# A change to a kernel

A Trainium2 kernel in raw Bass. Each change is traced through the code before it is run; then its result is given, and at the end why.

## The inputs

From the reference program:

~~~python
D_MODEL = 1024
BATCH = 1
SEQ = 256
DEPTH = 1
CHUNK = 64
N_META = 16
Q_BLOCK = 128
ROPE_THETA = 10000.0
NORM_EPS = 1e-6
NEG_INF = -1e30
FOX_HEADS = 8
FOX_HEAD_DIM = 64
DSA_HEADS = 8
Q_RANK = 256
KV_RANK = 128
QK_NOPE_DIM = 64
QK_ROPE_DIM = 32
V_HEAD_DIM = 64
IDX_HEADS = 4
IDX_HEAD_DIM = 64
IDX_ROPE_DIM = 32
IDX_TOPK_MAX = 256
N_EXPERTS = 32
TOP_K = 4
D_EXPERT = D_MODEL
SWIGLU_ALPHA = 1.702
SWIGLU_LIMIT = 7.0
EXPERT_BLOCK = 128
FOX_WIDTH = FOX_HEADS * FOX_HEAD_DIM
DSA_WIDTH = DSA_HEADS * V_HEAD_DIM
IN_SPLITS = (FOX_WIDTH, FOX_WIDTH, FOX_WIDTH, FOX_HEADS, Q_RANK, KV_RANK, QK_ROPE_DIM, IDX_HEAD_DIM, IDX_HEADS, D_MODEL, D_MODEL)
D_IN = sum(IN_SPLITS)
kernel_name = 'hybrid_fox_dsa_moe_meta_layer'
_drawn_inputs = setup_inputs
def setup_inputs(seed: int = 0) -> dict:
    key = jax.random.key(seed)
    ks = jax.random.split(key, 24)
    f32 = jnp.float32
    L = DEPTH
    def nrm(k, shape, scale):
        return jax.random.normal(k, shape, f32) * scale
    def gain(k, shape):
        return 1.0 + 0.02 * jax.random.normal(k, shape, f32)
    return {
        'x': nrm(ks[0], (BATCH, SEQ, D_MODEL), 1.0),
        'meta_tokens': nrm(ks[1], (N_META, D_MODEL), 1.0),
        'norm_mix_g': gain(ks[2], (L, D_MODEL)),
        'w_in': nrm(ks[3], (L, D_MODEL, D_IN), D_MODEL ** -0.5),
        'b_forget': nrm(ks[4], (L, FOX_HEADS), 0.1),
        'q_norm_g': gain(ks[5], (L, Q_RANK)),
        'w_uq': nrm(ks[6], (L, Q_RANK, DSA_HEADS * (QK_NOPE_DIM + QK_ROPE_DIM)), Q_RANK ** -0.5),
        'kv_norm_g': gain(ks[7], (L, KV_RANK)),
        'w_uk': nrm(ks[8], (L, DSA_HEADS, QK_NOPE_DIM, KV_RANK), KV_RANK ** -0.5),
        'w_uv': nrm(ks[9], (L, DSA_HEADS, KV_RANK, V_HEAD_DIM), KV_RANK ** -0.5),
        'w_qidx': nrm(ks[10], (L, Q_RANK, IDX_HEADS * IDX_HEAD_DIM), Q_RANK ** -0.5),
        'kidx_ln_g': gain(ks[11], (L, IDX_HEAD_DIM)),
        'kidx_ln_b': nrm(ks[12], (L, IDX_HEAD_DIM), 0.02),
        'w_branch_a': nrm(ks[13], (L, FOX_WIDTH, D_MODEL), FOX_WIDTH ** -0.5),
        'w_branch_b': nrm(ks[14], (L, DSA_WIDTH, D_MODEL), DSA_WIDTH ** -0.5),
        'w_out': nrm(ks[15], (L, D_MODEL, D_MODEL), D_MODEL ** -0.5),
        'norm_ffn_g': gain(ks[16], (L, D_MODEL)),
        'w_router': nrm(ks[17], (L, D_MODEL, N_EXPERTS), D_MODEL ** -0.5),
        'b_router': nrm(ks[18], (L, N_EXPERTS), 0.01),
        'w_gate_up': nrm(ks[19], (L, N_EXPERTS, D_MODEL, 2 * D_EXPERT), D_MODEL ** -0.5),
        'b_gate_up': nrm(ks[20], (L, N_EXPERTS, 2 * D_EXPERT), 0.01),
        'w_down': nrm(ks[21], (L, N_EXPERTS, D_EXPERT, D_MODEL), D_EXPERT ** -0.5),
        'b_down': nrm(ks[22], (L, N_EXPERTS, D_MODEL), 0.01),
        'norm_final_g': gain(ks[23], (D_MODEL,)),
    }
def setup_inputs(seed=0):
    import zlib
    import numpy as np
    out = dict(_drawn_inputs(seed))
    spreads = {}
    factors = {'kv_norm_g': 3.241, 'b_gate_up': 8.0, 'b_down': 8.0, 'norm_final_g': 2.904}
    for name, (base, spread) in spreads.items():
        noise = np.random.default_rng([zlib.crc32(name.encode()), seed]).standard_normal(out[name].shape)
        drawn = base * np.exp(spread * noise) if base else spread * noise
        out[name] = jnp.asarray(drawn.astype(out[name].dtype))
    for name, factor in factors.items():
        out[name] = (out[name] * factor).astype(out[name].dtype)
    return out
~~~

## The kernel

This version passes the check below. Parts that the changes do not touch are left out, as marked.

~~~python
import concourse.bass as bass
from concourse import mybir
from contextlib import ExitStack
P = 128
D = 1024
SEQ = 256
META = 16
KEYS = META + SEQ
CH = D // P
HEADS = 8
HD = 64
NOPE, ROPE = 64, 32
QK = NOPE + ROPE
QRANK, KVRANK = 256, 128
IH, ID = 4, 64
TOPK_SEL = 64
EXPERTS, TOPK = 32, 4
ARENA = 32352
CAP = 64
PAIRS = EXPERTS // 2
RCOLS = EXPERTS + 2
EPS = 1e-6
# ... lines 23 to 26 left out
MID = 8 + QRANK + KVRANK + ROPE + ID + IH
# ... lines 28 to 31 left out
TILES = [(P, META), (P, META + P), (META, 0)]
WIDTH = [META + P, META + 2 * P]
K_ID, K_LT, K_ONE, K_FM, K_CM, K_IOTA, K_COS, K_SIN = 0, 128, 256, 384, 656, 928, 992, 1040
K_THR = 1088
KCOLS = 1092
# ... lines 37 to 39 left out
GU_ROWS = 4
DN_ROWS = 2 * GU_ROWS
EWIDTH = GU_ROWS * 2 * D
ESLOT = 2 * NSLOT * SLOT // EWIDTH
GU_LOADS = CH // GU_ROWS
EXPERT_LOADS = GU_LOADS + 1
# ... lines 46 to 48 left out
QWIDTH = EWIDTH // QUARTERS
UNROLL = 2
TURN_LOADS = 2 * UNROLL * EXPERT_LOADS
TURN_USES = TURN_LOADS // ESLOT
# ... lines 53 to 59 stand in the diff
KEPT_EXPERT = 2 * UNROLL * KEPT_TURN + 1
# ... lines 61 to 65 left out
BIAS_TURN = KEPT_TURN + 1
# ... lines 67 to 69 left out
V_MIX, V_FFN, V_Q, V_KV, V_ROWS = 0, 8, 16, 18, 19
# ... lines 71 to 105 left out
def build(nc, x, meta, w_in, b_forget, w_uq, w_uk, w_uv, w_qidx, kln_g, kln_b, w_a, w_b, w_out,
# ... lines 107 to 114 left out
    with ctx:
        def sb(name, cols, dt=f32):
            return ctx.enter_context(nc.sbuf_tensor(name, [P, cols], dt))
        def sem(name):
            return ctx.enter_context(nc.semaphore(name))
        ring = sb("ring", NSLOT * SLOT)
        kst = sb("kst", KCOLS)
        h1 = sb("h1", 2 * D)
        vT = sb("vT", V_ROWS)
# ... lines 124 to 127 left out
        st = sb("st", 64)
# ... lines 129 to 136 left out
        def take(n):
            at[0] += n
            assert at[0] <= ARENA, at[0]
            return arena[:, at[0] - n:at[0]]
# ... lines 141 to 197 left out
        prm = [late[:, 512 + n * P:512 + (n + 1) * P] for n in range(2)]
# ... lines 199 to 205 stand in the diff
        braw = [hT[32 * n:32 * n + EXPERTS, D:2 * D] for n in (1, 2)]
# ... lines 207 to 212 left out
        xg = squares.rearrange("p (c j) -> p c j", c=CH)
        pick = take(2 * P).rearrange("p (t j) -> p t j", t=2)
        pickg = take(4 * CAP).rearrange("p (e t j) -> p e t j", e=2, t=2)
# ... lines 216 to 224 left out
        bdn = arena[0:EXPERTS, kept_at[at_merged]:kept_at[at_merged] + D]
# ... lines 226 to 232 stand in the diff
        gfin = more[:, 3 * D:4 * D]
        ident = kst[:, K_ID:K_ID + P]
# ... lines 235 to 238 left out
        iota = kst[:, K_IOTA:K_IOTA + CAP]
        thr = kst[:, K_THR:K_THR + SEQ // CAP]
        cos = kst[:, K_COS:K_COS + 48].rearrange("p (t n) -> p t n", t=3)
        sin = kst[:, K_SIN:K_SIN + 48].rearrange("p (t n) -> p t n", t=3)
        psum = ctx.enter_context(nc.psum_tensor("psum", [P, 8 * 512], f32))
# ... lines 244 to 249 stand in the diff
        s_vec2 = sem("latent_vectors_loaded")
        s_idn = sem("identity_loaded")
        s_kst = sem("constants_loaded")
        s_bias = sem("biases_loaded")
        s_mixw = sem("small_mixer_weights_loaded")
        s_btf = sem("biases_transposed")
        s_bT = sem("biases_in_sbuf")
# ... lines 257 to 300 left out
        s_hss = sem("h_squares_summed")
# ... lines 302 to 308 stand in the diff
        s_rank = sem("ranks_counted")
# ... lines 310 to 313 left out
        s_np = sem("pass_count_ready")
# ... lines 315 to 322 stand in the diff
        s_pick = sem("pick_ready")
        s_pkg = sem("gated_picks_ready")
        s_gath = sem("pair_gathered")
        s_xg0 = sem("first_quarter_of_first_gather_in_sbuf")
        s_xg = sem("gathered_in_sbuf")
        s_pgf = sem("gated_pick_transposed")
        s_pgt = sem("gated_pick_in_sbuf")
        s_glu = sem("glu_clamped")
        s_lin = sem("features_of_odd_expert_out_of_psum")
        s_low = sem("features_of_even_expert_out_of_psum")
# ... lines 333 to 347 stand in the diff
        s_ach = sem("scalar_step")
# ... lines 349 to 367 left out
        def cols(first, n):
            return slice(first, first + n) if isinstance(first, int) else bass.ds(first, n)
        def strided(row, c, j):
            return row.rearrange("q (b p j) -> q b j p", p=P, j=j)[:, c // j, c % j, :]
        def slot(n):
            return ring[:, (n % NSLOT) * SLOT:(n % NSLOT + 1) * SLOT]
        def eslot(k):
            home, n = divmod(k % ESLOT, ESLOT // 2)
            return (ring if home else more)[:, n * EWIDTH:(n + 1) * EWIDTH]
# ... lines 377 to 390 left out
        def _(sp):
# ... lines 392 to 548 left out
                    whole_pass(b)
# ... lines 550 to 557 stand in the diff
# ... lines 558 to 563 left out
            for dst, src in ((bfor, b_forget), (klng, kln_g), (klnb, kln_b), (brt, b_router)):
                pool.dma_start(dst[:], src.broadcast_to([P, dst.shape[1]])).then_inc(s_late, 16)
            pool.dma_start(kst[:, P:KCOLS], consts[:, P:KCOLS]).then_inc(s_kst, 16)
# ... lines 567 to 583 left out
        def _(sc):
# ... lines 585 to 679 left out
            for i, (b, t, h) in enumerate(ITEMS):
# ... lines 681 to 684 left out
                sc.activation(pr[:, i % 3, 0:w], sm[:, i % 3, 0:w], ACT.Exp, scale=-1.0,
                              bias=st[:, 16 + i % 3:17 + i % 3],
                              accum_out=rk[:, i:i + 1]).then_inc(s_exp, 1)
# ... lines 688 to 695 left out
# ... lines 696 to 710 stand in the diff
                              bias=st[:, 24 + t:25 + t]).then_inc(s_rex, 1)
            sc.wait_ge(s_np, 1)
            n_pass = sc.value_load(npi[0:1, 0:1], min_val=1, max_val=SEQ // CAP)
            def rows_out(tb, o, home, read=None):
                slot_done(sc, tb, o)
                if read is not None:
                    sc.wait_ge(s_act, read)
                sc.activation(gl.rearrange("q (b j p) -> q b j p", p=P, j=DN_ROWS),
                              banks(home, home + 2).rearrange("q (b p j) -> q b j p", p=P, j=DN_ROWS),
                              ACT.Copy).then_inc(s_gl, 1)
# ... lines 721 to 755 stand in the diff
                              ACT.Copy).then_inc(s_bT, 1)
                sigmoid(b * EXPERTS)
# ... lines 758 to 762 left out
                sc.activation(gT, bank[1][0:EXPERTS, 0:2 * P], ACT.Copy).then_inc(s_gT, 1)
# ... lines 764 to 767 left out
                tb = sc.snap(b * TURNS + (TURNS - 1))
                expert_pair(tb, 0, False)
# ... lines 770 to 787 stand in the diff
# ... lines 788 to 792 left out
            def scaled(dst, src, vec, cols):
                return v.tensor_tensor(dst, src, vec.unsqueeze(2).broadcast_to([P] + cols), ALU.mult)
# ... lines 795 to 824 left out
            def scaled_features(t):
                rows, col = TILES[t]
                wait_emptied(dve, ("xT", t, 1))
                dve.wait_ge(s_rb, t + 1)
# ... lines 829 to 834 stand in the diff
                          job_bank("vec")[:, V_FFN:V_Q].rearrange("p (j b) -> p b j", j=GU_ROWS))
            empty_end(v.tensor_copy(vT[:, 0:V_FFN], job_bank("vec")[:, 0:V_FFN]), "vec")
# ... lines 837 to 976 left out
            for m in range(4):
# ... lines 978 to 986 left out
# ... lines 987 to 1009 stand in the diff
            msk = rk[:, 192:256]
            def add_projected(t, n):
                name = ("out", t, n)
                wait_filled(dve, name)
                dst = h1[:, t * D + 512 * n:t * D + 512 * (n + 1)]
                empty_end(v.tensor_tensor(dst, dst, job_bank(name), ALU.add), name)
            def features_out(t, n):
                name = ("hT", t, n)
                wait_filled(dve, name)
                src = job_bank(name).rearrange("p (c k) -> p c k", c=4)
# ... lines 1020 to 1027 stand in the diff
                dve.wait_ge(s_hri, t + 1)
            def choose(t):
# ... lines 1030 to 1039 left out
                v.tensor_scalar(st[:, 24 + t:25 + t], m8[:, 0:1], -1.0, None, ALU.mult).then_inc(s_rmx, 1)
            def rank_tile(t):
                dve.wait_ge(s_rank, t + 1)
# ... lines 1043 to 1049 stand in the diff
            add_projected(1, 0)
# ... lines 1051 to 1063 left out
            v.tensor_copy(npi[:], st[:, 49:50]).then_inc(s_np, 1)
            dve.wait_ge(s_np, 1)
            n_pass = dve.value_load(npi[0:1, 0:1], min_val=1, max_val=SEQ // CAP)
            bias = biasT[:].rearrange("p (m e) -> p m e", e=EXPERTS)
            STEPS, FIRST_STEPS = 3, 1 + 4 + 4
            TURN_STEPS = 2 * UNROLL * STEPS
            PASS_STEPS = FIRST_STEPS + (EXPERTS - 1) * STEPS + 1
            def gate_weights(mlink, b):
                dve.wait_ge(s_rex, 2)
# ... lines 1073 to 1075 left out
                mlink(v.tensor_tensor(gt3, ex.rearrange("p (t e) -> p t e", t=2),
# ... lines 1077 to 1082 stand in the diff
                    step[0] += 1
# ... lines 1084 to 1098 stand in the diff
                    return v.tensor_tensor(dst.rearrange("p (m j) -> p m j", m=8), src,
                                           bias[:, m:m + 8, cols(e, 1)].broadcast_to([P, 8, CAP]), ALU.add)
                dve.wait_ge(s_tf, x + 1)
                mlink(with_bias(glu, rows[:, :, 0:CAP], 0))
                if read is None:
                    mlink(with_bias(lin, rows[:, :, CAP:2 * CAP], 8))
                else:
                    with_bias(lin, rows[:, :, CAP:2 * CAP], 8).then_inc(read, 1)
                v.tensor_scalar(glu, glu, 7.0, None, ALU.min).then_inc(s_glu, 1)
                if read is not None:
                    dve.wait_ge(read, count)
                mlink(v.tensor_scalar(lin, lin, 7.0, -7.0, ALU.min, ALU.max))
            def activated(mlink, x, glu=glu):
# ... lines 1112 to 1176 stand in the diff
                    mlink = expert_steps(dve.snap(b * PASS_STEPS + j * TURN_STEPS + FIRST_STEPS))
                    for u in range(UNROLL):
                        expert_pair(mlink, tb, u, j, False)
                j = TURNS - 1
# ... lines 1181 to 1197 stand in the diff
            tr = nc.tensor.transpose
            def loaded(n):
                pe.wait_ge(slot_loaded[n % NSLOT], 16 * (n // NSLOT + 1))
            def used(last, n):
                last.then_inc(wide_used[n % ESLOT], 1)
# ... lines 1203 to 1511 left out
            def route(t, n):
                wait_emptied(pe, ("hT", t, n))
                wrv = wr[:].rearrange("p (c e) -> p c e", c=CH)
                for c in range(4 * n, 4 * n + 4):
                    ins = mm(bank[7 - t][:, 0:EXPERTS], hT[:, c, t * P:(t + 1) * P], wrv[:, c, :],
# ... lines 1517 to 1531 stand in the diff
            for t in range(2):
# ... lines 1533 to 1562 left out
            residual_features(1, 1)
# ... lines 1564 to 1570 stand in the diff
            mm(rb[:, 96:128], ltri, mk[1], start=False, stop=False)
            mm(rb[:, 128:160], ones, mk[1], start=False, stop=True).then_inc(s_rank, 1)
# ... lines 1573 to 1585 stand in the diff
                    ins = tr(bank[home + m // 4][:, (m % 4) * P:(m % 4 + 1) * P], gl[:, m * P:(m + 1) * P], ident)
                ins.then_inc(s_tf, 1)
            def arrived(tb, o):
                idx = GU_LOADS + o
# ... lines 1590 to 1593 left out
# ... lines 1594 to 1616 stand in the diff
                    if is_kept and kept == 0 and j == KEPT_FROM[0]:
                        pe.wait_ge(s_kept, kept_loads[0])
                    for n in range(2):
                        for h in range(2):
                            part = w[:, h * D + n * 512:h * D + (n + 1) * 512]
                            if is_kept:
                                piece = kept_at[KEPT_BASE[kept] + (j - KEPT_FROM[kept]) * 4 + 2 * h + n]
# ... lines 1624 to 1644 stand in the diff
                else:
                    arrived(tb, o)
                idx = GU_LOADS + o
# ... lines 1648 to 1692 stand in the diff
# ... lines 1693 to 1695 left out
                elif left == 0 and q == QUARTERS - 1:
                    pe.wait_ge(s_seventh, ahead[0])
                elif q < QUARTERS - 1:
                    pe.wait_ge(quarter_loaded[left, q], ahead[0])
                else:
                    pe.wait_ge(wide_loaded[idx % ESLOT], b * (16 * PASS_USES) + 16 * PASS_USES)
            def end_down(idx, b, c0, c1, home, rows):
                for c in range(c0, c1):
                    end_part(idx, c, CH, b)
                    ins = down_chunk(c, eslot(idx)[:, c * D:(c + 1) * D], c == 0, c == CH - 1, home, rows)
                    if c % 2 == 1:
                        used(ins, idx)
            def last_pair(tb, b):
                u = UNROLL - 1
# ... lines 1710 to 1761 stand in the diff
                    expert_pair(tb, u, False, u)
                for t in range(2):
# ... lines 1764 to 1777 stand in the diff
                        expert_pair(tb, u)
# ... lines 1779 to 1787 stand in the diff
# ... lines 1788 to 1797 left out
    half = ROPE // 2
    inv = (np.float32(10000.0) ** (-np.arange(half, dtype=np.float32) / np.float32(half))).astype(np.float32)
    for t, (rows, col) in enumerate(TILES):
# ... lines 1801 to 1826 left out
~~~

## The check

Each version is built for the chip and then run in the instruction-level simulator with its race detector on. The run must end, and the outputs must be finite and agree with the reference within bounds. A version can fail by a data race, a semaphore race, a deadlock, NaN or inf, wrong values, a read of memory that it has not written, or a refusal by the build. The simulator fills memory that was never written with NaN and refuses most reads of bytes that still belong to an earlier tile. The race detector takes semaphore waits and drains, with what follows from them, as order. Queue order serves between TensorE's matmuls and transposes, except in the row-tile case below; on another engine it does not order a compute instruction's write after an earlier compute instruction's read, whatever the distance. It also counts as data races, when nothing orders them, two engines on one PSUM bank and 32-partition quadrant, reads included; two matmuls from different row tiles of one tiling mode into one bank and quadrant; and two Pool instructions in which different Q7 cores both read or both write the same 16 partitions, the cores being counted from each operand's start partition. A wait on an engine's compute instruction covers its earlier compute instructions. Most reads of SBUF or PSUM bytes last written under another tensor's name are refused, padding included.

## Change 1, to the kernel above

~~~diff
--- before.py
+++ after.py
@@ -53,7 +53,7 @@
 TURNS = PAIRS // UNROLL
 KEPT_TURN = 5
 PIECE = 512
-KEPT_FROM = (1, 2)
+KEPT_FROM = (1, 1)
 KEPT_PIECES = [(GU_ROWS - j) * 2 * D // PIECE for j in KEPT_FROM]
 KEPT_BASE = (KEPT_PIECES[1], 0)
 KEPT_LOADS = 5
@@ -199,7 +199,6 @@
         pM = [late[0:META, 1024 * n:1024 * n + 2 * SEQ].rearrange("p (u k) -> p u k", u=2) for n in range(2)]
         logf = logf.rearrange("p (a n) -> p a n", a=4)
         at[0] = 0
-        hs = take(2 * D).rearrange("p (t n) -> p t n", t=2)
         hT = take(2 * D)
         gl, glu, lin = hT[:, 0:D], hT[:, D:D + 512], hT[:, D + 512:2 * D]
         sg = gl[:, 0:512]
@@ -226,7 +225,10 @@
         pickgT = wr[:]
         glu_end, pickgT_end = squares[:, 0:512], squares[:, 512:512 + 2 * P]
         gT = kst[0:EXPERTS, K_LT:K_LT + 2 * P]
+        ident_once = kst[:, K_ONE:K_ONE + P]
         yr = kst[:, K_FM:K_FM + 512]
+        unused = yr
+        zeros, eps = st[:, 40:42], st[:, 62:63]
         OUT_COLS = (slice(0, 256), slice(256, D))
         fin = more[:, 0:2 * D].rearrange("p (t n) -> p t n", t=2)
         spare = more[:, 2 * D:3 * D]
@@ -244,6 +246,9 @@
         bank = [psum[:, n * 512:(n + 1) * 512] for n in range(8)]
         def banks(a, b):
             return psum[:, a * 512:b * 512]
+        ODD, EVEN, SUMS = 0, 2, 4
+        def total(t):
+            return banks(SUMS + 2 * t, SUMS + 2 * t + 2)
         s_x = [sem(f"x_tile{t}_loaded") for t in range(3)]
         s_first = sem("first_half_of_first_weights_loaded")
         s_vec = sem("feature_vectors_loaded")
@@ -302,7 +307,6 @@
         s_hms = sem("h_mean_square_ready")
         s_hsd = sem("h_deviation_ready")
         s_hri = sem("h_scale_ready")
-        s_hs = sem("h_scaled")
         s_three = sem("third_quarter_of_projection_done")
         s_half = sem("first_half_of_projection_done")
         s_rt = sem("router_products_ready")
@@ -315,8 +319,6 @@
         s_bdn = sem("down_biases_loaded")
         s_gzf = sem("gates_transposed")
         s_gT = sem("gates_by_expert_in_sbuf")
-        s_bm = sem("gated_down_biases_ready")
-        s_ba = [sem(f"down_biases_of_tile{t}_added") for t in range(2)]
         s_gl = sem("gate_up_rows_in_sbuf")
         s_tf = sem("gate_up_transposed")
         s_pick0 = sem("first_pick_ready")
@@ -333,15 +335,13 @@
         s_sig = sem("sigmoid_ready")
         s_act = sem("activation_ready")
         s_y = sem("down_rows_in_sbuf")
-        s_sc = sem("rows_scattered")
-        s_acc = [sem(f"rows_of_tile{t}_added") for t in range(2)]
+        s_sum = [sem(f"rows_of_tile{t}_complete_in_psum") for t in range(2)]
+        s_begun = sem("pass_begun")
         s_fss = sem("final_squares_summed")
-        s_fms = sem("final_mean_square_ready")
         s_fsd = sem("final_deviation_ready")
         s_fri = sem("final_scale_ready")
-        s_bank = sem("first_bank_of_tile_holds_last_rows")
-        s_fg = sem("rows_of_tile1_times_gain")
-        s_fin = sem("output_rows_of_tile0_ready")
+        s_fg = sem("rows_of_tile0_times_gain")
+        s_fin0 = sem("output_rows_of_tile0_ready")
         s_fin1 = sem("output_rows_of_tile1_ready")
         s_out = sem("output_stored")
         s_dch = sem("vector_step")
@@ -550,8 +550,8 @@
             sp.wait_ge(wide_used[0], n_pass * (QUARTERS * PASS_USES))
             sp.dma_start(gfin, norm_final_g.rearrange("(a n) -> a n", a=1).broadcast_to([P, D])).then_inc(s_gfin, 16)
             for n, col in enumerate(OUT_COLS):
-                sp.wait_ge(s_fin, n + 1)
-                sp.dma_start(out[0, 0:P, col], fin[:, 0, col]).then_inc(s_out, 16)
+                sp.wait_ge(s_fin1, n + 1)
+                sp.dma_start(out[0, P:2 * P, col], fin[:, 1, col]).then_inc(s_out, 16)
             sp.wait_ge(s_out, 64)
         @block.gpsimd
         def _(pool):
@@ -696,15 +696,14 @@
             sc.activation(st[:, 60:61], st[:, 61:62], ACT.Sqrt)
             for t in range(2):
                 for n in range(2):
+                    k = 2 * t + n
                     wait_emptied(sc, ("out", t, n))
-                sc.activation(hs[:, t, :], h1[:, t * D:(t + 1) * D], ACT.Square,
-                              accum_out=st[:, 20 + t:21 + t]).then_inc(s_hss, 1)
+                    sc.activation(unused, h1[:, 512 * k:512 * (k + 1)], ACT.Square,
+                                  accum_out=st[:, 36 + k:37 + k]).then_inc(s_hss, 1)
+                    sc.wait_ge(s_hss, k + 1)
                 sc.wait_ge(s_hms, t + 1)
-                sc.activation(st[:, 22 + t:23 + t], st[:, 22 + t:23 + t], ACT.Sqrt).then_inc(s_hsd, 1)
-                sc.wait_ge(s_hri, t + 1)
-                sc.activation(hs[:, t, :].rearrange("q (b j p) -> q b j p", p=P, j=GU_ROWS),
-                              h1[:, t * D:(t + 1) * D].rearrange("q (b p j) -> q b j p", p=P, j=GU_ROWS),
-                              ACT.Copy, scale=st[:, 22 + t:23 + t]).then_inc(s_hs, 1)
+                sc.activation(st[:, 22 + t:23 + t], st[:, 22 + t:23 + t], ACT.Sqrt, scale=1.0 / D,
+                              bias=eps).then_inc(s_hsd, 1)
             for t in range(2):
                 sc.wait_ge(s_rmx, t + 1)
                 sc.activation(rk[:, 64 + 32 * t:96 + 32 * t], rk[:, 32 * t:32 * t + 32], ACT.Exp,
@@ -721,35 +720,39 @@
             def sigmoid(x, src=glu):
                 sc.wait_ge(s_glu, x + 1)
                 sc.activation(sg, src, ACT.Sigmoid, scale=1.702).then_inc(s_sig, 1)
-            def pick_out(x, home, dst=pickgT):
-                sc.wait_ge(s_pgf, x + 1)
-                sc.activation(dst[0:CAP, :], bank[home][0:CAP, 0:2 * P], ACT.Copy)
-                sc.activation(dst[CAP:2 * CAP, :], bank[home][0:CAP, 0:2 * P], ACT.Copy).then_inc(s_pgt, 1)
+            def pick_out(home, col=0, dst=pickgT):
+                src = bank[home][0:CAP, col:col + 2 * P]
+                sc.activation(dst[0:CAP, :], src, ACT.Copy)
+                sc.activation(dst[CAP:2 * CAP, :], src, ACT.Copy).then_inc(s_pgt, 1)
             def down_out(tb, o, home):
                 slot_done(sc, tb, o)
                 sc.activation(yr, bank[home], ACT.Copy).then_inc(s_y, 1)
             def expert_pair(tb, u, last):
                 a = tb * (2 * UNROLL) + 2 * u
                 o = 2 * EXPERT_LOADS * u
-                rows_out(tb, o + 1, 2, a + 1)
-                pick_out(a, 7)
+                rows_out(tb, o + 1, ODD, a + 1)
                 if last:
-                    pick_out(a + 1, 6, pickgT_end)
+                    sc.wait_ge(s_pgf, a + 2)
+                    pick_out(EVEN + 1)
+                    pick_out(EVEN + 1, 2 * P, pickgT_end)
                     sigmoid(a + 1, glu_end)
-                    down_out(tb, o + 2, 1)
-                    down_out(tb, o + 3, 0)
+                    down_out(tb, o + 2, EVEN)
+                    down_out(tb, o + 3, ODD)
                     return
-                down_out(tb, o + 2, 1)
+                sc.wait_ge(s_pgf, a + 1)
+                pick_out(EVEN + 1)
+                down_out(tb, o + 2, EVEN)
                 sigmoid(a + 1)
-                rows_out(tb, o + 4, 2, a + 2)
-                pick_out(a + 1, 7)
-                down_out(tb, o + 5, 1)
+                rows_out(tb, o + 4, EVEN, a + 2)
+                sc.wait_ge(s_pgf, a + 2)
+                pick_out(ODD + 1)
+                down_out(tb, o + 5, ODD)
                 sigmoid(a + 2)
             with sc.Fori(0, n_pass) as b:
-                sc.wait_ge(s_low, b * PAIRS + 1)
+                sc.wait_ge(s_begun, b + 1)
                 for n in range(2):
                     sc.dma_start(braw[n], b_gu[0, :, n * D:(n + 1) * D]).then_inc(s_bias, 16)
-                rows_out(sc.snap(b * TURNS), -1, 6)
+                rows_out(sc.snap(b * TURNS), -1, EVEN)
                 sc.wait_ge(s_btf, b + 1)
                 sc.activation(biasT[:].rearrange("p (h n) -> p h n", h=2),
                               banks(0, 2).rearrange("p (h n) -> p h n", h=2)[:, :, 0:CH * EXPERTS],
@@ -770,18 +773,16 @@
                 expert_pair(tb, 1, True)
             sc.activation(st[:, 60:61], st[:, 61:62], ACT.Sqrt)
             for t in range(2):
-                sc.wait_ge(s_acc[t], n_pass * EXPERTS)
-                sc.activation(spare, h1[:, t * D:(t + 1) * D], ACT.Square,
-                              accum_out=st[:, 28 + t:29 + t]).then_inc(s_fss, 1)
+                sc.wait_ge(s_sum[t], n_pass)
+                sc.activation(spare, total(t), ACT.Square, accum_out=st[:, 28 + t:29 + t]).then_inc(s_fss, 1)
                 sc.wait_ge(s_fss, t + 1)
-            sc.wait_ge(s_fms, 1)
-            sc.activation(st[:, 30:32], st[:, 30:32], ACT.Sqrt).then_inc(s_fsd, 1)
+            sc.activation(st[:, 30:32], st[:, 28:30], ACT.Sqrt, scale=1.0 / D, bias=eps).then_inc(s_fsd, 1)
             sc.wait_ge(s_fri, 1)
             sc.wait_ge(s_fg, 1)
             for n, col in enumerate(OUT_COLS):
-                sc.activation(fin[:, 1, col], fin[:, 1, col], ACT.Copy, scale=st[:, 31:32]).then_inc(s_fin1, 1)
-                sc.wait_ge(s_fin1, n + 1)
-                sc.dma_start(out[0, P:2 * P, col], fin[:, 1, col]).then_inc(s_out, 16)
+                sc.activation(fin[:, 0, col], fin[:, 0, col], ACT.Copy, scale=st[:, 30:31]).then_inc(s_fin0, 1)
+                sc.wait_ge(s_fin0, n + 1)
+                sc.dma_start(out[0, 0:P, col], fin[:, 0, col]).then_inc(s_out, 16)
         @block.vector
         def _(dve):
             v = nc.vector
@@ -829,6 +830,8 @@
                 v.tensor_tensor(xnT[:, :, col:col + rows], xr[:, :, t * P:(t + 1) * P],
                                 bank[7 - t][:, 0:P].unsqueeze(1).broadcast_to([P, CH, P]), ALU.mult).then_inc(s_xn, 1)
             dve.wait_ge(s_clear, 1)
+            v.memset(zeros, 0.0)
+            v.memset(eps, EPS)
             input_scale(0)
             wait_filled(dve, "vec")
             v.tensor_copy(vT[:, V_FFN:V_Q].rearrange("p (b j) -> p b j", j=GU_ROWS),
@@ -987,23 +990,23 @@
                 v.tensor_tensor(a, a, b_, ALU.add).then_inc(s_mg, 1)
             rk3 = rank[:].rearrange("p (t e) -> p t e", t=2)
             gt3 = gates[:].rearrange("p (t e) -> p t e", t=2)
-            def pick_tile(t, col):
-                return v.tensor_tensor(pick[:, t, :].rearrange("p (e j) -> p e j", e=2),
-                                       iota.unsqueeze(1).broadcast_to([P, 2, CAP]),
-                                       rk3[:, t, col].unsqueeze(2).broadcast_to([P, 2, CAP]), ALU.is_equal)
-            def pick_pair(col):
-                pick_tile(0, col)
-                return pick_tile(1, col)
+            def pick_tile(t, first):
+                for e in range(2):
+                    ins = v.tensor_scalar(pick[:, t, e * CAP:(e + 1) * CAP], iota, rk3[:, t, cols(first + e, 1)],
+                                          st[:, 22 + t:23 + t], ALU.is_equal, ALU.mult)
+                return ins
+            def pick_pair(first):
+                pick_tile(0, first)
+                return pick_tile(1, first)
             def gathered_first(n):
                 dve.wait_ge(s_gath, n * 2 + 1)
                 for k in range(2):
                     scaled(xg[:, 2 * k:2 * k + 2, :], bank[0][:, 256 * k:256 * (k + 1)].rearrange("p (c j) -> p c j", c=2),
                            vT[:, V_FFN + 2 * k:V_FFN + 2 * k + 2], [2, P]).then_inc(s_xg if k else s_xg0, 1)
-            def gathered(n, first=0):
-                for k in range(first, 2):
-                    dve.wait_ge(s_gath, n * 2 + (k + 1))
-                    scaled(xg[:, 4 * k:4 * k + 4, :], bank[k].rearrange("p (c j) -> p c j", c=4),
-                           vT[:, V_FFN + 4 * k:V_FFN + 4 * k + 4], [4, P]).then_inc(s_xg, 1)
+            def gathered(n, k, home):
+                dve.wait_ge(s_gath, n * 2 + (k + 1))
+                scaled(xg[:, 4 * k:4 * k + 4, :], bank[home].rearrange("p (c j) -> p c j", c=4),
+                       vT[:, V_FFN + 4 * k:V_FFN + 4 * k + 4], [4, P]).then_inc(s_xg, 1)
             lg = rk[:, 0:64].rearrange("p (t e) -> p t e", t=2)
             ex = rk[:, 64:128]
             wk = rk[:, 128:192]
@@ -1020,8 +1023,8 @@
                 empty_end(scaled(hT[:, 4 * n:4 * n + 4, t * P:(t + 1) * P], src,
                                  vT[:, V_FFN + 4 * n:V_FFN + 4 * n + 4], [4, P]), name)
             def row_scale(t):
-                dve.wait_ge(s_hss, t + 1)
-                v.tensor_scalar(st[:, 22 + t:23 + t], st[:, 20 + t:21 + t], 1.0 / D, EPS, ALU.mult,
+                dve.wait_ge(s_hss, 2 * t + 2)
+                v.tensor_tensor(st[:, 22 + t:23 + t], st[:, 36 + 2 * t:37 + 2 * t], st[:, 37 + 2 * t:38 + 2 * t],
                                 ALU.add).then_inc(s_hms, 1)
                 dve.wait_ge(s_hsd, t + 1)
                 v.reciprocal(st[:, 22 + t:23 + t], st[:, 22 + t:23 + t]).then_inc(s_hri, 1)
@@ -1043,7 +1046,7 @@
                 v.scalar_tensor_tensor(rk3[:, t, 0:EXPERTS], bank[7][:, 64 + 32 * t:96 + 32 * t], RANK0,
                                        msk[:, 32 * t:32 * t + 32], ALU.add, ALU.mult).then_inc(s_rkt, 1)
                 dve.wait_ge(s_rkt, t + 1)
-                pick_tile(t, slice(0, 2)).then_inc(s_pick0, 1)
+                pick_tile(t, 0).then_inc(s_pick0, 1)
             add_projected(0, 0)
             add_projected(0, 1)
             features_out(0, 0)
@@ -1077,6 +1080,7 @@
                                       st[:, 26:28].unsqueeze(2).broadcast_to([P, 2, EXPERTS]), ALU.mult))
                 dve.wait_ge(s_bT, b + 1)
                 v.tensor_scalar(gz, gt3, st[:, 50:51], None, ALU.mult)
+                v.tensor_scalar(ident_once, ident, st[:, 50:51], None, ALU.mult)
             def expert_steps(first):
                 step = [0]
                 def mlink(ins):
@@ -1084,15 +1088,13 @@
                     ins.then_inc(s_moe, 1)
                     dve.wait_ge(s_moe, first + step[0])
                 return mlink
-            def picks(mlink, g, pair):
+            def picks(g, pair):
                 for e in range(2):
                     for t in range(2):
-                        ins = v.tensor_tensor(pickg[:, e, t, :], pick[:, t, e * CAP:(e + 1) * CAP],
-                                              gt3[:, t, cols(pair + e, 1)].broadcast_to([P, CAP]), ALU.mult)
+                        ins = v.tensor_scalar(pickg[:, e, t, :], iota, rk3[:, t, cols(pair + e, 1)],
+                                              gt3[:, t, cols(pair + e, 1)], ALU.is_equal, ALU.mult)
                 ins.then_inc(s_pkg, 1)
-                dve.wait_ge(s_pkg, g + 1)
-                pick_pair(cols(pair + 2, 2)).then_inc(s_pick, 1)
-                dve.wait_ge(s_pick, g + 1)
+                pick_pair(pair + 2).then_inc(s_pick, 1)
             def clamped(mlink, x, e, home, read=None, count=None, glu=glu):
                 rows = banks(home, home + 2).rearrange("p (m j) -> p m j", m=8)
                 def with_bias(dst, src, m):
@@ -1112,65 +1114,37 @@
                 dve.wait_ge(s_sig, x + 1)
                 mlink(v.scalar_tensor_tensor(lin, lin, 1.0, glu, ALU.add, ALU.mult))
                 v.tensor_tensor(glu, lin, sg, ALU.mult).then_inc(s_act, 1)
-            def add_rows(x):
-                for t in range(2):
-                    dve.wait_ge(s_sc, x * 2 + (t + 1))
-                    half = h1[:, t * D:(t + 1) * D]
-                    v.tensor_tensor(half, half, banks(4 + 2 * t, 6 + 2 * t), ALU.add).then_inc(s_acc[t], 1)
-                for t in range(2):
-                    dve.wait_ge(s_acc[t], x + 1)
-            def add_last_rows(x, b):
-                for t in range(2):
-                    for n in range(2):
-                        if n == 0:
-                            dve.wait_ge(s_bank, b * 2 + (t + 1))
-                        else:
-                            dve.wait_ge(s_sc, x * 2 + (t + 1))
-                        part = h1[:, t * D + n * 512:t * D + (n + 1) * 512]
-                        ins = v.tensor_tensor(part, part, bank[4 + 2 * t + n], ALU.add)
-                    ins.then_inc(s_acc[t], 1)
-                for t in range(2):
-                    dve.wait_ge(s_acc[t], x + 1)
-            def expert_pair(mlink, tb, u, j, last, b=None):
+            def expert_pair(mlink, tb, u, j, last):
                 g = tb * UNROLL + u
                 x = tb * (2 * UNROLL) + 2 * u
                 pair = j * (2 * UNROLL) + 2 * u
-                picks(mlink, g, pair)
+                picks(g, pair)
                 if last:
-                    clamped(mlink, x + 1, pair + 1, 4, s_lin, g + 1, glu_end)
+                    clamped(mlink, x + 1, pair + 1, ODD, s_lin, g + 1, glu_end)
                     activated(mlink, x + 1, glu_end)
                     mlink(v.tensor_scalar(rank[:], rank[:], -float(CAP), None, ALU.add))
-                    add_rows(x)
-                    add_last_rows(x + 1, b)
                     return
-                gathered(g + 1)
-                add_rows(x)
-                clamped(mlink, x + 1, pair + 1, 4, s_lin, g + 1)
+                gathered(g + 1, 0, EVEN)
+                gathered(g + 1, 1, ODD)
+                clamped(mlink, x + 1, pair + 1, ODD, s_lin, g + 1)
                 activated(mlink, x + 1)
-                clamped(mlink, x + 2, pair + 2, 2, s_low, g + 2)
-                add_rows(x + 1)
+                clamped(mlink, x + 2, pair + 2, EVEN, s_low, g + 2)
                 activated(mlink, x + 2)
             with dve.Fori(0, n_pass) as b:
                 gathered_first(b * PAIRS)
-                gathered(b * PAIRS, 1)
+                gathered(b * PAIRS, 1, 1)
                 mlink = expert_steps(dve.snap(b * PASS_STEPS))
-                v.memset(st[:, 51:52], 0.0).then_inc(s_low, 1)
+                v.memset(st[:, 51:52], 0.0).then_inc(s_begun, 1)
                 mlink(v.tensor_scalar(rk3[:, :, EXPERTS:RCOLS], rk3[:, :, 0:2], -float(CAP), None, ALU.add))
                 gate_weights(mlink, b)
                 x = b * EXPERTS
-                clamped(mlink, x, 0, 4)
+                clamped(mlink, x, 0, EVEN, s_low, b * PAIRS + 1)
                 activated(mlink, x)
                 with dve.Fori(0, BIAS_TURN) as j:
                     tb = dve.snap(b * TURNS + j)
                     mlink = expert_steps(dve.snap(b * PASS_STEPS + j * TURN_STEPS + FIRST_STEPS))
                     for u in range(UNROLL):
                         expert_pair(mlink, tb, u, j, False)
-                for t in range(2):
-                    dve.wait_ge(s_bm, b * 2 + (t + 1))
-                    half = h1[:, t * D:(t + 1) * D]
-                    v.tensor_tensor(half, half, banks(4 + 2 * t, 6 + 2 * t), ALU.add).then_inc(s_ba[t], 1)
-                for t in range(2):
-                    dve.wait_ge(s_ba[t], b + 1)
                 v.memset(st[:, 50:51], 0.0)
                 with dve.Fori(BIAS_TURN, TURNS - 1) as j:
                     tb = dve.snap(b * TURNS + j)
@@ -1181,17 +1155,16 @@
                 tb = dve.snap(b * TURNS + j)
                 mlink = expert_steps(dve.snap(b * PASS_STEPS + j * TURN_STEPS + FIRST_STEPS))
                 expert_pair(mlink, tb, 0, j, False)
-                expert_pair(mlink, tb, 1, j, True, b)
+                expert_pair(mlink, tb, 1, j, True)
             dve.wait_ge(s_gfin, 16)
-            v.tensor_tensor(fin[:, 1, :], h1[:, D:2 * D], gfin, ALU.mult).then_inc(s_fg, 1)
-            dve.wait_ge(s_fss, 2)
-            v.tensor_scalar(st[:, 30:32], st[:, 28:30], 1.0 / D, EPS, ALU.mult, ALU.add).then_inc(s_fms, 1)
+            dve.wait_ge(s_fss, 1)
+            v.tensor_tensor(fin[:, 0, :], total(0), gfin, ALU.mult).then_inc(s_fg, 1)
             dve.wait_ge(s_fsd, 1)
             v.reciprocal(st[:, 30:32], st[:, 30:32]).then_inc(s_fri, 1)
             dve.wait_ge(s_fri, 1)
             for col in OUT_COLS:
-                v.scalar_tensor_tensor(fin[:, 0, col], h1[:, col], st[:, 30:31], gfin[:, col],
-                                       ALU.mult, ALU.mult).then_inc(s_fin, 1)
+                v.scalar_tensor_tensor(fin[:, 1, col], total(1)[:, col], st[:, 31:32], gfin[:, col],
+                                       ALU.mult, ALU.mult).then_inc(s_fin1, 1)
         @block.tensor
         def _(pe):
             mm = nc.tensor.matmul
@@ -1517,15 +1490,17 @@
                              start=c == 0, stop=c == CH - 1)
                 if n == 1:
                     ins.then_inc(s_rt, 1)
-            def gather(k):
+            def tokens_of(t, c):
+                return strided(h1[:, t * D:(t + 1) * D], c, GU_ROWS)
+            def gather(k, home):
                 for c in range(4):
                     for t in range(2):
-                        ins = mm(bank[k][:, c * P:(c + 1) * P], hs[:, t, (4 * k + c) * P:(4 * k + c + 1) * P],
+                        ins = mm(bank[home][:, c * P:(c + 1) * P], tokens_of(t, 4 * k + c),
                                  pick[:, t, :], start=t == 0, stop=t == 1)
                 ins.then_inc(s_gath, 1)
             def gather_first(t, k):
                 for c in range(4):
-                    ins = mm(bank[k][:, c * P:(c + 1) * P], hs[:, t, (4 * k + c) * P:(4 * k + c + 1) * P],
+                    ins = mm(bank[k][:, c * P:(c + 1) * P], tokens_of(t, 4 * k + c),
                              pick[:, t, :], start=t == 0 and c == 0, stop=t == 1 and c == 3)
                 if t == 1:
                     ins.then_inc(s_gath, 1)
@@ -1564,7 +1539,6 @@
             route(1, 0)
             route(1, 1)
             pe.wait_ge(s_pick0, 1)
-            pe.wait_ge(s_hs, 1)
             wait_emptied(pe, last_jobs[0])
             gather_first(0, 0)
             pe.wait_ge(s_mask, 2)
@@ -1573,13 +1547,14 @@
             wait_emptied(pe, last_jobs[1])
             gather_first(0, 1)
             pe.wait_ge(s_pick0, 2)
-            pe.wait_ge(s_hs, 2)
             gather_first(1, 0)
             pe.wait_ge(s_np, 1)
             n_pass = pe.value_load(npi[0:1, 0:1], min_val=1, max_val=SEQ // CAP)
             gather_first(1, 1)
             for n in range(2, ROT):
                 wait_emptied(pe, last_jobs[n])
+            for n in range(4):
+                mm(bank[SUMS + n][:, 0:2], ident, zeros, start=True, stop=True)
             def features(x, home):
                 pe.wait_ge(s_gl, x + 1)
                 for m in range(CH):
@@ -1594,23 +1569,20 @@
             def first_half(o):
                 left = PASS_LOADS - 1 - (TURNS - 1) * TURN_LOADS - GU_LOADS - o
                 pe.wait_ge(half_loaded[left], ahead[0])
-            def gate_up(tb, o, e, home, fresh, between, before_end, kept=None, ending=False,
-                        first_pass_rows=None):
+            def gate_up(tb, o, e, home, kept=None, ending=False, first_rows=None, first_whole=None):
                 for c in range(CH):
                     k, j = divmod(c, GU_ROWS)
-                    if c == 0 and first_pass_rows is not None:
-                        pe.wait_ge(s_xg0, first_pass_rows)
-                    elif c == (2 if first_pass_rows is not None else 0) or c == 4:
-                        if fresh is not None:
-                            pe.wait_ge(s_xg, fresh + (c // 4 + 1))
+                    if first_rows is not None:
+                        if c == 0:
+                            pe.wait_ge(s_xg0, first_rows)
+                        elif c == 2 or c == 4:
+                            pe.wait_ge(s_xg, first_whole + c // 4 + 1)
                     if ending and j == 0:
                         first_half(o + k)
                     if j == (GU_ROWS // 2 if ending else 0):
                         arrived(tb, o + k)
                         if o + k == GU_LOADS - 1 and e == 1:
                             pe.wait_ge(s_ahead, ahead[1])
-                    if c == CH - 1:
-                        before_end()
                     idx = GU_LOADS + o + k
                     w = eslot(idx)[:, 2 * j * D:2 * (j + 1) * D]
                     is_kept = kept is not None and k == 1 and j >= KEPT_FROM[kept]
@@ -1624,21 +1596,19 @@
                                 part = arena[:, piece:piece + PIECE]
                             ins = mm(bank[home + n][h * CAP:(h + 1) * CAP, :], xg[:, c, e * CAP:(e + 1) * CAP],
                                      part, start=c == 0, stop=c == CH - 1)
-                        if c == n == 0 and first_pass_rows is not None:
+                        if c == n == 0 and first_rows is not None:
                             ins.then_inc(s_eighth, 1)
                     used(ins, idx)
-                    if c == 3 and between is not None:
-                        between()
-            def pick_rows(x, e, home=7):
+            def pick_rows(e, home, col=0):
                 for t in range(2):
-                    ins = tr(bank[home][0:CAP, t * P:(t + 1) * P], pickg[:, e, t, :], ident)
+                    ins = tr(bank[home][0:CAP, col + t * P:col + (t + 1) * P], pickg[:, e, t, :], ident)
                 ins.then_inc(s_pgf, 1)
-            def down_chunk(c, w, first, last, home=1, rows=glu):
+            def down_chunk(c, w, first, last, home, rows=glu):
                 for n in range(2):
                     ins = mm(bank[home][n * CAP:(n + 1) * CAP, :], rows[:, c * CAP:(c + 1) * CAP],
                              w[:, n * 512:(n + 1) * 512], start=first, stop=last)
                 return ins
-            def down(tb, o, x, ending=False):
+            def down(tb, o, x, home, ending=False):
                 pe.wait_ge(s_act, x + 1)
                 if ending:
                     first_half(o)
@@ -1648,45 +1618,43 @@
                 for c in range(CH):
                     if ending and c == CH // 2:
                         arrived(tb, o)
-                    ins = down_chunk(c, eslot(idx)[:, c * D:(c + 1) * D], c == 0, c == CH - 1)
+                    ins = down_chunk(c, eslot(idx)[:, c * D:(c + 1) * D], c == 0, c == CH - 1, home)
                     if c % 2 == 1:
                         used(ins, idx)
-            def scatter(x, picked=pickgT, each_bank=False):
+            def add_to_sum(t, n, rows, values):
+                return mm(bank[SUMS + 2 * t + n], rows, values, start=False, stop=False, skip_group_check=True)
+            def scatter(x, picked=pickgT, complete=False):
                 pe.wait_ge(s_pgt, x + 1)
                 pe.wait_ge(s_y, x + 1)
                 for t in range(2):
                     for n in range(2):
-                        ins = mm(bank[4 + 2 * t + n], picked[n * CAP:(n + 1) * CAP, t * P:(t + 1) * P],
-                                 yr[n * CAP:(n + 1) * CAP, :], start=True, stop=True)
-                        if each_bank and n == 0:
-                            ins.then_inc(s_bank, 1)
-                    ins.then_inc(s_sc, 1)
+                        ins = add_to_sum(t, n, picked[n * CAP:(n + 1) * CAP, t * P:(t + 1) * P],
+                                         yr[n * CAP:(n + 1) * CAP, :])
+                    if complete:
+                        ins.then_inc(s_sum[t], 1)
             ahead, passes, kept_loads = [None, None], [None], [None]
             def expert_pair(tb, u, ending=False, kept=None):
                 g = tb * UNROLL + u
                 x = tb * (2 * UNROLL) + 2 * u
                 o = 2 * EXPERT_LOADS * u
-                def odd_features():
-                    pe.wait_ge(s_acc[0], x + 1)
-                    features(x + 1, 4)
-                def even_gates():
-                    pe.wait_ge(s_pkg, g + 1)
-                def even_rows_added():
-                    for t in range(2):
-                        pe.wait_ge(s_acc[t], x + 1)
+                gate_up(tb, o, 1, ODD, kept, ending)
                 pe.wait_ge(s_low, g + 1)
-                gate_up(tb, o, 1, 2, None, None, even_gates, kept, ending)
-                pick_rows(x, 0)
-                down(tb, o + 2, x, ending)
                 pe.wait_ge(s_pick, g + 1)
-                gather(0)
-                pe.wait_ge(s_y, x + 1)
-                gather(1)
+                gather(0, EVEN)
+                pe.wait_ge(s_gl, x + 2)
+                gather(1, ODD)
+                pe.wait_ge(s_pkg, g + 1)
+                pick_rows(0, EVEN + 1)
+                pe.wait_ge(s_xg, g * 2 + 3)
+                down(tb, o + 2, x, EVEN, ending)
+                pe.wait_ge(s_xg, g * 2 + 4)
+                features(x + 1, ODD)
                 scatter(x)
-                gate_up(tb, o + 3, 0, 2, g * 2 + 2, odd_features, even_rows_added, None, ending)
-                pick_rows(x + 1, 1)
-                down(tb, o + 5, x + 1, ending)
-                features(x + 2, 2)
+                gate_up(tb, o + 3, 0, EVEN, None, ending)
+                pe.wait_ge(s_lin, g + 1)
+                pick_rows(1, ODD + 1)
+                down(tb, o + 5, x + 1, ODD, ending)
+                features(x + 2, EVEN)
                 scatter(x + 1)
             def end_part(idx, c, parts, b):
                 left, q = PASS_LOADS - 1 - idx, c * QUARTERS // parts
@@ -1710,52 +1678,51 @@
                 g = tb * UNROLL + u
                 x = tb * (2 * UNROLL) + 2 * u
                 first = PASS_LOADS - ESLOT
-                pe.wait_ge(s_low, g + 1)
                 for c in range(CH):
                     k, j = divmod(c, GU_ROWS)
                     idx = first + k
                     end_part(idx, j, GU_ROWS, b)
-                    if c == CH - 1:
-                        pe.wait_ge(s_pkg, g + 1)
                     for n in range(2):
                         for h in range(2):
-                            ins = mm(bank[2 + n][h * CAP:(h + 1) * CAP, :], xg[:, c, CAP:2 * CAP],
+                            ins = mm(bank[ODD + n][h * CAP:(h + 1) * CAP, :], xg[:, c, CAP:2 * CAP],
                                      eslot(idx)[:, (2 * j + h) * D + n * 512:(2 * j + h) * D + (n + 1) * 512],
                                      start=c == 0, stop=c == CH - 1)
                     used(ins, idx)
-                pick_rows(x, 0)
-                pick_rows(x + 1, 1, 6)
-                features(x + 1, 4)
+                pe.wait_ge(s_low, g + 1)
+                pe.wait_ge(s_pkg, g + 1)
+                pick_rows(0, EVEN + 1)
+                pick_rows(1, EVEN + 1, 2 * P)
+                features(x + 1, ODD)
                 pe.wait_ge(s_act, x + 1)
-                end_down(first + 2, b, 0, CH, 1, glu)
+                end_down(first + 2, b, 0, CH, EVEN, glu)
                 pe.wait_ge(s_act, x + 2)
-                end_down(first + 3, b, 0, CH // 4, 0, glu_end)
                 pe.wait_ge(s_lin, g + 1)
+                end_down(first + 3, b, 0, CH // 4, ODD, glu_end)
                 scatter(x)
-                end_down(first + 3, b, CH // 4, CH, 0, glu_end)
-                for t in range(2):
-                    pe.wait_ge(s_acc[t], x + 1)
+                end_down(first + 3, b, CH // 4, CH, ODD, glu_end)
                 scatter(x + 1, pickgT_end, True)
                 pe.wait_ge(s_pick, g + 1)
-                gather(0)
-                gather(1)
+                gather(0, 0)
+                gather(1, 1)
             with pe.Fori(0, n_pass) as b:
                 x = pe.snap(b * EXPERTS)
                 ahead[0] = pe.snap(b * 16 + 16)
                 ahead[1] = pe.snap(b * 32 + 32)
                 arrivals = (QUARTERS, 1, 1)
                 passes[0] = [pe.snap(b * (16 * n) + 16 * n) for n in arrivals]
-                def biases_loaded():
-                    pe.wait_ge(s_bias, b * 32 + 32)
                 kept_loads[0] = pe.snap(b * (16 * KEPT_LOADS) + 16 * KEPT_LOADS)
-                gate_up(pe.snap(b * TURNS), -GU_LOADS, 0, 6, x, None, biases_loaded,
-                        first_pass_rows=pe.snap(b + 1))
+                gate_up(pe.snap(b * TURNS), -GU_LOADS, 0, EVEN, first_rows=pe.snap(b + 1), first_whole=x)
+                pe.wait_ge(s_bias, b * 32 + 32)
                 bias_features()
-                features(x, 4)
+                features(x, EVEN)
+                pe.wait_ge(s_bT, b + 1)
                 with pe.Fori(0, KEPT_TURN) as j:
                     tb = pe.snap(b * TURNS + j)
                     for u in range(UNROLL):
                         expert_pair(tb, u)
+                for t in range(2):
+                    for n in range(2):
+                        add_to_sum(t, n, ident_once, h1[:, t * D + n * 512:t * D + (n + 1) * 512])
                 passes[0] = None
                 tb = pe.snap(b * TURNS + KEPT_TURN)
                 for u in range(UNROLL):
@@ -1764,14 +1731,10 @@
                     ins = tr(bank[1][0:EXPERTS, t * P:(t + 1) * P], gz[:, t, :], ident)
                 ins.then_inc(s_gzf, 1)
                 pe.wait_ge(s_bdn, ahead[0])
-                for t in range(2):
-                    pe.wait_ge(s_acc[t], x + 4 * BIAS_TURN)
                 pe.wait_ge(s_gT, b + 1)
                 for t in range(2):
                     for n in range(2):
-                        ins = mm(bank[4 + 2 * t + n], gT[:, t * P:(t + 1) * P], bdn[:, n * 512:(n + 1) * 512],
-                                 start=True, stop=True)
-                    ins.then_inc(s_bm, 1)
+                        add_to_sum(t, n, gT[:, t * P:(t + 1) * P], bdn[:, n * 512:(n + 1) * 512])
                 with pe.Fori(BIAS_TURN, TURNS - 1) as j:
                     tb = pe.snap(b * TURNS + j)
                     for u in range(UNROLL):
@@ -1779,9 +1742,6 @@
                 tb = pe.snap(b * TURNS + (TURNS - 1))
                 expert_pair(tb, 0, True)
                 last_pair(tb, b)
-                for t in range(2):
-                    pe.wait_ge(s_acc[t], x + EXPERTS)
-                    pe.wait_ge(s_ba[t], b + 1)
 _INS = ['x', 'meta_tokens', 'w_in', 'b_forget', 'w_uq', 'w_uk', 'w_uv', 'w_qidx', 'kidx_ln_g', 'kidx_ln_b',
         'w_branch_a', 'w_branch_b', 'w_out', 'norm_mix_g', 'norm_ffn_g', 'q_norm_g', 'kv_norm_g',
         'w_router', 'b_router', 'w_gate_up', 'b_gate_up', 'w_down', 'b_down', 'norm_final_g']
~~~

### Trace

1. The hunks in order.
 - `KEPT_FROM` (1,2)→(1,1): kept pieces 12+8→12+12, `KEPT_BASE` (8,0)→(12,0).
 - `hs` removed; `hT` moves 2048 columns down in `arena`.
 - New names `ident_once` (kst 256:384), `unused`=`yr` (kst 384:896), `zeros` (st 40:42), `eps` (st 62:63).
 - `ODD`=banks 0-1, `EVEN`=2-3, `SUMS`=4-7.
 - Semaphores: `s_hs`, `s_bm`, `s_ba`, `s_sc`, `s_acc`, `s_fms`, `s_bank`, `s_fin` go; `s_sum`, `s_begun`, `s_fin0` come.
 - SP stores tile 1, ACT tile 0.
 - ACT: squares in halves into st 36:40; Sqrt takes scale and bias; homes change; the end reads PSUM totals.
 - DVE: picks by two-scalar `tensor_scalar`; `gathered` takes a home; `add_rows` gone; the first `clamped` gets `s_low`; `s_begun` on the memset.
 - PE: gathers read `h1`; scatters accumulate into banks 4-7 with `start=False`; `h1` and the down biases are added by matmul.

2. Kept pieces: (4-1)*2*1024/512 = 12 each, 24 in all, 4 more than before; 4*512 = 2048 columns, exactly what removing `hs` frees. `kept_at` and the kept DMAs are left out, so `KEPT_LOADS = 5` cannot be tested here.

3. Is `ident_once` clobbered by `gT`? `gT` is kst[0:32, 128:384], which overlaps kst[0:32, 256:384]. PE reads `ident_once` in `add_to_sum(t, n, ident_once, ...)` before the transposes that end in `ins.then_inc(s_gzf, 1)`, and ACT fills `gT` from those transposes. The overwrite therefore comes later. On pass 2 `st[:, 50:51]` is 0, so the matmul adds 0 to the sums. Closed by the `s_gzf` chain.

4. Do banks 4-7 accumulate correctly? `mm(bank[SUMS + n][:, 0:2], ident, zeros, start=True, stop=True)` covers 128 partitions. The Trainium skill's PSUM page states that such a first matmul clears the bits of the whole 2 KiB bank in the written quadrants and leaves data alone. Columns 0:2 become 0 with bits set; on other columns the first `start=False` matmul overwrites. `zeros` is set by DVE long before the `s_np` that PE awaits. Bank 7's readers in `rank_tile` also precede `s_np`. The values close.

5. Picks. `tensor_scalar(pick, iota, rk3[...], st[:, 22+t], is_equal, mult)` gives the scaled selection, and st 22+t is final because `row_scale` ends on `s_hri`. Both pointer scalars come from tiles used as fp32. `h1` is no longer modified in the loop, so gathers on later passes still see h. `pickg` no longer reads `pick`, so the removed `s_pkg` wait has no RAW or WAR left to serve. `pick` is rewritten only after `gathered` of the previous pair waited on `s_gath`. Closed.

6. Pass start, b=0. `s_xg` gets 1 from `gathered_first` and 1 from `gathered(0, 1, 1)`; PE waits 1 at c=2 and 2 at c=4, in banks 2-3. `bias_features` runs only after both, so the gathered banks 0-1 have been read. `pe.wait_ge(s_bT, b + 1)` guards banks 0-1 before the ODD gate_up. ACT starts the bias DMAs on `s_begun` 1, incremented by the memset. Closed.

7. `s_low` before: memset 1 plus 15 pairs, 16 per pass. Now the first `clamped` gives 1 with count `b * PAIRS + 1`, plus 15 pairs, still 16. PE in pair 0 waits `s_low` ≥ 1 before `gather(0, EVEN)`. Consistent.

8. What else does the new `read` argument alter? In `clamped`, with `read is None`, `mlink(with_bias(lin, ...))` is a counted step; otherwise the line is `with_bias(lin, ...).then_inc(read, 1)`, which does not touch `s_moe`. So `clamped` has 3 mlinks without `read` (glu, lin, final lin clamp) and 2 with it. `activated` has 1 mlink, the `scalar_tensor_tensor`.

9. The constants are `STEPS, FIRST_STEPS = 3, 1 + 4 + 4`, and no hunk touches them. For later experts: 2 + 1 = 3 = `STEPS`. For the first section before the change: 1 (the `rk3` extra columns), the gate weights, then 3 + 1 = 4. The constant 9 assigns 4 to `gate_weights`: one mlink is shown on `gt3`, and three lines are left out before it. The old code agreed with itself only with 4 there; fewer would have stopped it, and the three terms 1, 4, 4 match section by section.

10. After the change the first section has 1 + 4 + 2 + 1 = 8. The only lines added in `gate_weights` are `v.tensor_scalar(ident_once, ...)`, which carries no mlink. So does anything supply the ninth increment? The only increment of `s_moe` printed is inside `mlink`, and the memset increments `s_begun`. Nothing in the diff does.

11. Following DVE with b=0, j=0, u=0: `expert_steps` starts with first = 0*PASS_STEPS + 0*TURN_STEPS + 9 = 9. `picks` has no mlink and proceeds. `gathered(1, 0, EVEN)` and `gathered(1, 1, ODD)` wait for `s_gath` 3 and 4, which PE reaches: `s_low` is 1, `s_pick` is 1, `s_gl` 2 comes from ACT's `rows_out(..., ODD, a+1)` after `s_act` 1. Then `clamped(mlink, 1, 1, ODD, s_lin, 1)` waits `s_tf` 2; PE gets there after `s_xg` 3 and 4, the down of expert 0 and `features(1, ODD)`.

12. There `mlink(with_bias(glu, ...))` raises `s_moe` from 8 to 9, then executes `dve.wait_ge(s_moe, 9 + 1)`. The only increments come from DVE instructions behind that wait, so 10 never arrives. DVE stands before `s_lin` and `s_glu`; ACT then waits in `sigmoid(1)` for `s_glu` 2, and PE for `s_lin` 1 before `pick_rows(1, ODD + 1)`. Nothing moves again.

13. Remaining places. In the end section `s_sum[t]` rises once per pass and ACT waits `n_pass`. DVE reads `total(0)` after `s_fss` 1, so ACT and DVE do not share a sum bank then. DVE's read of `total(1)` follows `s_fri`, itself after both squares. `s_out` reaches 64 from four stores. `passes` and slot counts keep their old per-load `used` calls. No earlier failure follows from these lines.

14. Ranking: the missing `s_moe` step is met on every schedule, in the first pass at the first odd expert, before any output is stored. The residual doubt is the three left-out lines of `gate_weights` and unseen arena reuse after the shift. The forecast is a hang on `s_moe`, whose constant `FIRST_STEPS` still counts 9 where 8 steps are now taken.

Verdict before the run: it deadlocks (chance of passing: 4 in 100).

### Result

The version deadlocked.

~~~text
DeadlockException: Deadlock detected!
simulate(): machine quiescent with 10 timeline(s) still parked — deadlock:
  Core 0: DVE waits for an instruction of its own.
  The program has branches, so an instruction said to be still to come may never run.
  Core 0: DVE is stuck at I-5282 (FusedRegOps, just before kernel.py:1101): vector_expert_step (Sem240) is 9 and must be >= 10. DVE I-1986 (TensorScalarPtr, kernel.py:1138) adds 1 on each pass of its loop, and DVE is stuck in that loop at I-5282; 41 more instructions would add to it.
  Core 0: PL is stuck at I-5227 (EventSemaphore, just after kernel.py:582): barrier_Pool_Activation_PE_DVE_SP_gather (Sem96) is 0 and must be >= 4. SP I-5224 (Drain, just after kernel.py:554) would add 1, but comes 238 instructions after I-145, where SP is stuck; 3 more instructions would add to it.
  Core 0: ACT is stuck at I-1056 (Activation, kernel.py:722): glu_clamped (Sem222) is 1 and must be >= 2. DVE I-2024 (TensorScalarPtr, kernel.py:1109) adds 1 on each pass of its loop, and DVE is stuck in that loop at I-5282; 11 more instructions would add to it.
  Core 0: PE is stuck at I-3907 (Matmult, kernel.py:1604): features_of_odd_expert_out_of_psum (Sem223) is 0 and must be >= 1. DVE I-2148 (TensorTe
~~~

## Trying a fix

Step 12 of the trace found this fault: `vector_expert_step` is `s_moe`, stuck at 9 of 10 at kernel line 1101, inside `mlink`. As step 10 counts, the first section now takes 8 steps, so `FIRST_STEPS` must be 8; `PASS_STEPS` follows from it.

~~~diff
--- before.py
+++ after.py
@@ -1069,5 +1069,5 @@
             n_pass = dve.value_load(npi[0:1, 0:1], min_val=1, max_val=SEQ // CAP)
             bias = biasT[:].rearrange("p (m e) -> p m e", e=EXPERTS)
-            STEPS, FIRST_STEPS = 3, 1 + 4 + 4
+            STEPS, FIRST_STEPS = 3, 1 + 4 + 3
             TURN_STEPS = 2 * UNROLL * STEPS
             PASS_STEPS = FIRST_STEPS + (EXPERTS - 1) * STEPS + 1
~~~

The first turn now starts at 8, so the first odd expert waits for 9, which its own instruction supplies. Each later expert takes 3 steps and the rank update 1, so 8 + 31*3 + 1 also gives the next pass its right base. The patch adds no storage and no wait. What remains is a second fault behind the hang, likely only in left-out lines: the kept loads, the moved arena columns or the reused columns of `st`. Chance of passing: 77 in 100.

The patched version passed the check.

The message places the stuck wait just before kernel line 1101. That line is the return in `with_bias`; the wait itself stands in `mlink`, at line 1089, so line 1101 is not inside `mlink` as the try says. The pass agrees with the count of 8. The 102 increments per pass are 8 + 93 + 1; the run tests `PASS_STEPS` only if it takes more than one pass, and the number of passes is not printed. It also meets the forecast's doubts, likely placed in left-out lines, about the kept loads, the moved arena columns and the reused `st` columns, though no run tested those hunks alone; the patched version was not run on a chip. The patch cures the fault, adds no order and gives up neither an overlap nor a part of the change. No other printed constant needs mending.

## Why change 1 failed

The deciding rule is in the code: `mlink` waits for `first + step[0]`, so each `first` must equal the increments already made. Before the change the opening `clamped` had no `read`, so its `lin` bias add went through `mlink`, and the count agreed with `FIRST_STEPS`. A chip would hang too, since nothing else printed increments the semaphore; a chip was not run.

The trace in hindsight. Steps 8 to 12 decided it: the recount of `mlink` calls with and without `read`, then the comparison with the constant. These steps hold.

Step 9 inferred four increments in `gate_weights` although three of its lines are left out. The failing run settles that doubt, since 1 + 4 + 2 + 1 + 1 gives the value that it reports, and the pass of the patched version agrees.

Step 2 left the kept loads open, and step 3 takes on trust ACT's wait before it fills `gT`, because that line is left out. The failing run stopped too early to test either. The patched version keeps both arrangements and passed, so the check finds no fault in them.

To carry over. When an edit turns a chained step into one that increments another semaphore, recount the chained increments of that section and compare them with every constant that sets a later section's starting wait value.
